# A change to a kernel

A Trainium2 kernel in raw Bass. Each change is traced through the code before it is run; then its result is given, and at the end why.

## The inputs

From the reference program:

~~~python
D_MODEL = 1024
BATCH = 1
SEQ = 512
DEPTH = 2
RET_HEADS = 4
RET_DK = 128
RET_DV = 128
FOX_HEADS = 8
FOX_DH = 64
D_FF = 2816
CHUNK = 128
Q_BLOCK = 128
ROPE_BASE = 10000.0
EPS = 1e-6
RET_QK = RET_HEADS * RET_DK
RET_V = RET_HEADS * RET_DV
FOX_W = FOX_HEADS * FOX_DH
IN_SPLITS = (RET_QK, RET_QK, RET_V, RET_V, FOX_W, FOX_W, FOX_W, FOX_HEADS, D_MODEL, D_MODEL)
IN_COLS = sum(IN_SPLITS)
BLOCK = 128
NORM_EPS = 1e-6
SWA_WINDOW = 128
SWA_HEADS = 4
SWA_KV_HEADS = 2
SWA_HEAD_DIM = 64
CONV_WIDTH = 256
CONV_K = 3
MLA_HEADS = 4
MLA_Q_RANK = 256
MLA_KV_RANK = 128
MLA_NOPE_DIM = 64
MLA_ROPE_DIM = 32
MLA_V_DIM = 64
ROPE_THETA = 10000.0
SB_HEADS = 4
SB_HEAD_DIM = 64
GROUP_WIDTH = 256
N_GROUPS = 4
D_MIX = GROUP_WIDTH * N_GROUPS
A_Q = SWA_HEADS * SWA_HEAD_DIM
A_KV = SWA_KV_HEADS * SWA_HEAD_DIM
SB_W = SB_HEADS * SB_HEAD_DIM
D_IN = int(sum(IN_SIZES))
SPLIT_IDX = [int(v) for v in np.cumsum(IN_SIZES)[:-1]]
_drawn_inputs = setup_inputs
def setup_inputs(seed=0):
    out = dict(first_inputs(seed))
    for name, value in second_inputs(seed + 1).items():
        if name != "x":
            out[name + "_2"] = value
    return out
def setup_inputs(seed=0):
    import zlib
    import numpy as np
    out = dict(_drawn_inputs(seed))
    spreads = {}
    factors = {'ret_norm': 3.362,
     'norm_ffn2': 2.733,
     'attn_sinks_2': 8.0,
     'conv_b_2': 8.0,
     'mla_q_norm_2': 5.922,
     'mla_kv_norm_2': 3.596}
    for name, (base, spread) in spreads.items():
        noise = np.random.default_rng([zlib.crc32(name.encode()), seed]).standard_normal(out[name].shape)
        drawn = base * np.exp(spread * noise) if base else spread * noise
        out[name] = __import__('jax').numpy.asarray(drawn.astype(out[name].dtype))
    for name, factor in factors.items():
        out[name] = (out[name] * factor).astype(out[name].dtype)
    return out
~~~

## The kernel

This version passes the check below. Parts that the changes do not touch are left out, as marked.

~~~python
from contextlib import ExitStack
import numpy as np
import concourse.bass as bass
import concourse.mybir as mybir
F32 = mybir.dt.float32
F32R = mybir.dt.float32r
I32 = mybir.dt.int32
BF16 = mybir.dt.bfloat16
ALU = mybir.AluOpType
ACT = mybir.ActivationFunctionType
AX_X = mybir.AxisListType.X
P = 128
D, S, DEPTH, F = 1024, 512, 2, 2816
KD = D // P
TT = S // P
KF = F // P
RH, RDK = 4, 128
FH, FDH = 8, 64
FF_W = FDH + FH
FF_COLS = KD * FF_W + P - FF_W
MH, M_NOPE, M_ROPE, M_V, QR, KVR = 4, 64, 32, 64, 256, 128
MLA_K = 112
SWH, SDH = 4, 64
BH, BDH = 4, 64
# ... lines 25 to 31 left out
UNITS = 8
PANEL = UNITS * P
# ... lines 34 to 36 left out
KT_MAJOR = 16
# ... lines 38 to 52 left out
BT_AQ = BT_AK + 1
BT_UQ = BT_AQ + 2
BT_DQ = BT_UQ + 1
BT_UKV = BT_DQ + 2
BT_DK = BT_UKV + 1
BT_CONV = BT_DK + 2
BT_GATE = BT_CONV + 6
BT_WOUT = BT_GATE + KD
LAYER2 = BT_WOUT + KD
SECOND = DEPTH * LAYER1
# ... lines 63 to 78 left out
READY = (0, 1, 4, 5, 6, 7, 2, 3)
class At:
# ... lines 81 to 89 left out
    def done(self, panels=1):
        return self.four * SLOTS + (self.more + panels)
# ... lines 92 to 96 left out
class Steps:
    def __init__(self, sem, *names, started=0):
        self.sem, self.names, self.n, self.started = sem, names, len(names), started
    def at(self, round_, name):
        return self.sem, round_ * self.n + (self.names.index(name) + 1 + self.started)
    def before(self, round_):
        return self.sem, round_ * self.n + self.started
def build(nc, stream, x_in, vec, const, decay, rope, ff_w, pos, rows, out):
    ctx = ExitStack()
    with ctx:
# ... lines 107 to 110 left out
        def sem(name):
            return ctx.enter_context(nc.semaphore(name))
        bank = [ctx.enter_context(nc.psum_tensor(f"bank{i}", [P, S], F32)) for i in range(8)]
# ... lines 114 to 136 left out
        ident, ones = cst[:, C_ID:C_ID + P], cst[:, C_ONE:C_ONE + P]
# ... lines 138 to 227 left out
        cgs = sb("cgs", [P, S], F32, qkv_mem)
# ... lines 229 to 235 left out
        ckh = sb("ckh", [P, S], F32R, lat_mem)
        ckl = sb("ckl", [P, S], F32R, lat_mem)
# ... lines 238 to 252 left out
        lsg = sb("lsg", [P, 2, 10 * P], F32, qkv_mem)
# ... lines 254 to 260 left out
        gsum = sb("gsum", [P, 4, TT], F32, qkv_mem)
# ... lines 262 to 275 left out
        ygh = sb("ygh", [P, KD, S], F32R, out_mem)
        ygl = sb("ygl", [P, KD, S], F32R, out_mem)
# ... lines 278 to 281 left out
        panel_done = sem("panel_done")
# ... lines 283 to 303 left out
        ffs = Steps(sem("forget_dve"), "H", "L", "Z", "ZB", "LF", "C")
        ffs_pe = Steps(sem("forget_pe"), "FF")
        ffs_act = Steps(sem("forget_act"), "ABS", "EXP", "LN")
        rg = Steps(sem("rg_dve"), "T", started=1)
        rg_act = Steps(sem("rg_act"), "S", started=1)
        ret_sc, ret_pv, ret_tr = (Steps(sem(f"ret_{k}_pe"), "P") for k in ("scores", "values", "turned"))
# ... lines 310 to 316 left out
        fx_s, fx_v = ([Steps(sem(f"fox_{k}_{e}_pe"), "P") for e in "ab"] for k in ("scores", "values"))
        fx_t = [Steps(sem(f"fox_turned_{e}_pe"), "T0", "T1", "T2") for e in "ab"]
        fx_y = Steps(sem("fox_out_pe"), "TR")
        fx_q = Steps(sem("fox_qk_dve"), "CA", "CB", "QA", "QB", "KA", "KB")
        fx_m = [Steps(sem(f"fox_max_{e}_dve"), "M", "N") for e in "ab"]
        fx_o = [Steps(sem(f"fox_values_{e}_dve"), "E", "R", "O") for e in "ab"]
# ... lines 323 to 326 left out
        mrg_d = Steps(sem("merge_dve"), "G", "R", "F", "M", "L")
# ... lines 328 to 331 left out
        lat_pe = Steps(sem("latent_pe"), "COL", "BC")
        lat = Steps(sem("latent_dve"), "SUM", "I", "GQ", "GK", "N0", "N1", "L0", "NK", "L1", "LK")
# ... lines 334 to 339 stand in the diff
        mla_sc = Steps(sem("mla_scores_pe"), "SC")
        mla_mx = Steps(sem("mla_max_dve"), "M", "N")
        mla_ex = Steps(sem("mla_exp_act"), "X")
        mla_pe = Steps(sem("mla_values_pe"), "T0", "T1", "T2", "V")
        mla_dve = Steps(sem("mla_values_dve"), "E", "R", "O")
        mla_ev = Steps(sem("mla_values_act"), "E0", "E2")
        swa_sc = Steps(sem("swa_scores_pe"), "SC")
        swa_mx = Steps(sem("swa_max_dve"), "M", "S", "N")
        swa_ex = Steps(sem("swa_exp_act"), "X", "K")
        swa_pe = Steps(sem("swa_values_pe"), "T0", "T1", "V")
        swa_dve = Steps(sem("swa_values_dve"), "E", "Q", "R", "O")
# ... lines 351 to 355 left out
        sb_dve = Steps(sem("stick_values_dve"), "T")
        sb_act = Steps(sem("stick_values_act"), "P", "O")
        gn_pe = Steps(sem("group_pe"), "COL", "T0", "T1", "T2", "BC")
        gn = Steps(sem("group_dve"), "SUM", "I0", "C", "N0", "N1", "I1", "N2", "DG", "B0", "B1")
        gn_act = Steps(sem("group_act"), "S1", "Q0", "Q1", "S0", "D0", "S2", "D1")
        gate_in = Steps(sem("gate_in_dve"), "G")
# ... lines 362 to 366 left out
        x_tr = Steps(sem("x_turned_pe"), "T")
        x_tok = Steps(sem("x_turned_act"), "E")
        rows_in = sem("rows_in")
        out_pe = Steps(sem("out_pe"), "T0", "T1", "T2")
# ... lines 371 to 376 left out
        next_tr = Steps(sem("next_turned_pe"), "T")
# ... lines 378 to 390 left out
        OUT_BANKS = ((4, 5, 6, 7), (0, 1, 2, 3))
# ... lines 392 to 394 left out
        def rest_done(d):
            rest = KF - KT_MAJOR
# ... lines 397 to 418 left out
        def _(pe):
            def mm3(o, w, rhs_h, rhs_l, first, last):
                s, c = w
                pe.matmul(o, wh[:, s, c], rhs_h, start=first, stop=False)
                pe.matmul(o, wh[:, s, c], rhs_l, start=False, stop=False)
                return pe.matmul(o, wl[:, s, c], rhs_h, start=False, stop=last)
            def unit(u):
                return slice(u * P, (u + 1) * P)
            def panel_ready(at):
                pe.wait_ge(split_lo, at.done())
            def x_ready(n, d):
                pe.wait_ge(*prep.at(n * KD + d, "XL"))
            def col_panel(o, at):
                panel_ready(at)
                for k in range(KD):
                    last = mm3(o, (at.slot, unit(k)), xh[:, k, :], xl[:, k, :], k == 0, k == KD - 1)
                last.then_inc(panel_done, 1)
# ... lines 436 to 441 left out
            def chain_bc(n, b):
                pe.wait_ge(*chain.at(n, "DG"))
                pe.matmul(bank[b][:], ones, diag[:], start=True, stop=True).then_inc(chain_bc_pe.sem, 1)
# ... lines 445 to 472 left out
            def ffn_out(f, idx):
# ... lines 474 to 487 left out
                rest = KF - KT_MAJOR
# ... lines 489 to 525 left out
            def retention(l, idx):
                def head(h, first):
# ... lines 528 to 536 stand in the diff
                    pe.wait_ge(*ret.at(it, "KR"))
                    if not first:
# ... lines 539 to 545 left out
                    col_panel(bank[3][:], at + 3)
# ... lines 547 to 572 left out
            def fox_turn(it, b):
                pe.wait_ge(*fx_o[1].at(it, "O"))
# ... lines 575 to 577 left out
            def forgetting(l, idx):
                pairs = FH // 2
                def pair(t2, first, last_pair):
                    it = l * pairs + t2
                    at = idx + (t2 * 2 + 2)
                    def v(e):
                        return slice(t2 * P + e * FDH, t2 * P + (e + 1) * FDH)
                    col_panel(bank[0][:], at)
                    if not first:
# ... lines 587 to 592 stand in the diff
                        pe.wait_ge(*fx_l.at(it - 1, "YL"))
                    col_panel(bank[1][:], at + 1)
                    pe.wait_ge(*fx_x[1].at(it, "X"))
# ... lines 596 to 602 stand in the diff
                col_panel(bank[0][:], idx)
# ... lines 604 to 610 stand in the diff
                for t2 in range(1, pairs - 1):
                    pair(t2, False, False)
                pair(pairs - 1, False, True)
# ... lines 614 to 618 left out
            def merge(l, idx):
# ... lines 620 to 626 left out
                def tile(q, at, it):
# ... lines 628 to 632 left out
                    branch(f, (at + 1).slot, FH // 2, RH, yfh, yfl).then_inc(panel_done, 1)
                end = l * (FH // 2) + FH // 2 - 1
                for q in range(2):
# ... lines 636 to 641 left out
                    branch(f, slot, FH // 2, RH, yfh, yfl, None if q else lambda: pe.wait_ge(*fx_l.at(end, "YL")))\
# ... lines 643 to 713 left out
            def stick_after(m, h):
                pe.wait_ge(*sb_keep.at(m * BH + h, "K"))
# ... lines 716 to 727 left out
            def stick_values(m, h):
                pe.wait_ge(*sb_act.at(m * BH + h, "P"))
                for qt in range(TT):
                    for j in range(qt + 1):
                        at = STICK_AT[j] + (qt - j) * P
                        last = pe.matmul(bank[6][:, qt * BDH:(qt + 1) * BDH], lsg[:, h % 2, at:at + P],
# ... lines 734 to 736 left out
            def fill(m, c):
                it = m * 2
                gate0 = m * KD
# ... lines 740 to 746 stand in the diff
                q0 = At(0, SECOND + m * LAYER2)
                n = FINAL + 1 + m
# ... lines 749 to 770 left out
                if m == 0:
                    token_major(q0 + BT_TM, (4, 5, 6, 7), TM_COLS, lambda k: pe.wait_ge(*hyb_xl.at(k, "XL")),
# ... lines 773 to 794 left out
                pe.matmul(bank[6][:], ones, diag_k[:], start=True, stop=True).then_inc(lat_pe.sem, 1)
                pe.wait_ge(*pj.at(m, "Q1"))
                col_panel(bank[3][:], q0 + BT_AQ + 1)
                pe.wait_ge(*lat.at(m, "LK"))
                uq, ukv = (q0 + BT_UQ).slot, (q0 + BT_UKV).slot
                panel_ready(q0 + BT_UQ)
                for h in range(MH):
                    for k in range(2):
                        last = mm3(bank[4 + h][:], (uq, unit(2 * h + k)), cqh[:, k, :], cql[:, k, :], k == 0, k == 1)
                last.then_inc(panel_done, 1)
                for i, free in enumerate(("KV", "AK")):
                    pe.wait_ge(*pj.at(m, free))
                    col_panel(bank[i][:], q0 + BT_DQ + i)
# ... lines 808 to 814 stand in the diff
                    o = bank[4 + t // 2][:, (t % 2) * GROUP:(t % 2 + 1) * GROUP]
                    w = slice(MH * M_NOPE, MH * (M_NOPE + M_V))
                    tok = slice(t * P, (t + 1) * P)
                    pe.matmul(o, ckh[:, tok], wh[:, ukv, w], start=True, stop=False)
                    pe.matmul(o, ckl[:, tok], wh[:, ukv, w], start=False, stop=False)
                    pe.matmul(o, ckh[:, tok], wl[:, ukv, w], start=False, stop=True)
                pe.wait_ge(*mla.at(m, "R2"))
                for k in range(KD):
                    c = KR_AT + k * KR_W
                    last = mm3(bank[6][:], (ukv, slice(c, c + P)), xh[:, k, :], xl[:, k, :], k == 0, k == KD - 1)
                last.then_inc(panel_done, 1)
                for i in range(2):
                    pe.wait_ge(*kv_act.at(m, f"N{i}"))
# ... lines 828 to 831 left out
                for h in range(MH):
# ... lines 833 to 835 left out
                    if h:
                        pe.wait_ge(*mla_dve.at(it - 1, "O"))
# ... lines 838 to 843 left out
                for h in range(SWH):
# ... lines 845 to 857 left out
                    pe.wait_ge(*(swa_dve.at(it - 1, "O") if h else mla_dve.at(m * MH + MH - 1, "O")))
                    swa_values(m, h)
                    turn_x(batches[2])
                for h in range(BH):
                    it = m * BH + h
                    if h == 0:
                        fill(m, MH + SWH)
                        pe.wait_ge(*swa_dve.at(m * SWH + SWH - 1, "O"))
                        pe.wait_ge(*gate_in.at(m * KD + 1, "G"))
                    if h < BH - 1:
                        if h:
                            pe.wait_ge(*sb_dve.at(it - 1, "T"))
                        stick_scores(m, h + 1)
                    stick_after(m, h)
                    if h < BH - 1:
# ... lines 873 to 883 stand in the diff
                def turn(y, i):
                    pe.wait_ge(*gn.at(m, f"N{i}"))
                    for c in range(2):
                        for t in range(TT):
# ... lines 888 to 895 stand in the diff
                turn(y_sb, 2)
                def by_token(o, t, k, yh, yl, at, c, first, last):
                    tok = slice(t * P, (t + 1) * P)
                    pe.matmul(o, yh[:, k, tok], wh[:, at.slot, c], start=first, stop=False)
                    pe.matmul(o, yl[:, k, tok], wh[:, at.slot, c], start=False, stop=False)
                    return pe.matmul(o, yh[:, k, tok], wl[:, at.slot, c], start=False, stop=last)
                w0 = q0 + BT_WOUT
                pe.wait_ge(*gate_in.at(m * KD + KD - 1, "G"))
                for j, k in enumerate(READY):
                    at, c = w0 + j // 2, slice(j % 2 * S, (j % 2 + 1) * S)
# ... lines 906 to 912 left out
                    if j == 1:
                        pe.wait_ge(*gn.at(m, "DG"))
                        pe.wait_ge(*gate_y.at(m * KD + 2, "Y"))
                        pe.matmul(bank[0][:], ones, diag[:], start=True, stop=True).then_inc(gn_pe.sem, 1)
                pe.wait_ge(*gn.at(m, "B1"))
                pe.wait_ge(*gate_y.at(m * KD + 5, "Y"))
                def turn_next(t):
                    pe.wait_ge(*next_h.at(t, "H"))
                    for c in range(2):
                        for i in range(KD // 2):
                            d = c * (KD // 2) + i
# ... lines 924 to 946 stand in the diff
                        panel_ready(at)
                        c = slice(k % 2 * S, k % 2 * S + TM_COLS)
                        last = by_token(bank[4 + t][:, 0:TM_COLS], t, k, xh, xl, at, c, k == 0, k == KD - 1)
                        if t == TT - 1 and k % 2 == 1:
                            last.then_inc(panel_done, 1)
                    if turned:
                        turn_next(turned)
            with pe.Fori(0, DEPTH) as l:
# ... lines 955 to 970 left out
                for k in range(KD):
                    c = slice(k * FF_W, k * FF_W + P)
                    pe.matmul(bank[4][:], ffh[:, c], xh[:, k, :], start=k == 0, stop=False)
                    pe.matmul(bank[4][:], ffh[:, c], xl[:, k, :], start=False, stop=False)
                    last = pe.matmul(bank[4][:], ffl[:, c], xh[:, k, :], start=False, stop=k == KD - 1)
# ... lines 976 to 982 stand in the diff
                merge(l, p0 + AT_MERGE)
# ... lines 984 to 991 left out
        def _(act):
            def high(at, first=False):
                act.wait_ge(raw_in[at.raw], at.landed())
                if not first:
                    act.wait_ge(panel_done, at.done(1 - SLOTS))
# ... lines 997 to 1057 left out
            def fox_probs(it, e):
                act.wait_ge(*fx_m[e].at(it, "N"))
# ... lines 1060 to 1078 left out
            def forgetting(l, idx):
                pairs = FH // 2
# ... lines 1081 to 1100 left out
            def merge(l, idx):
                def tile(d, gate_at, out_at):
# ... lines 1103 to 1105 left out
                    act.wait_ge(*mrg_d.at(it, "G"))
# ... lines 1107 to 1123 left out
            def mla_probs(m, h):
                it = m * MH + h
                act.wait_ge(*mla_mx.at(it, "N"))
# ... lines 1127 to 1134 left out
            def swa_probs(m, h):
                it = m * SWH + h
                act.wait_ge(*swa_mx.at(it, "N"))
# ... lines 1138 to 1146 left out
            def stick_logs(m, h):
# ... lines 1148 to 1154 left out
                act.activation(buf, buf, ACT.Exp, scale=-1.0).then_inc(sb_ln.sem, 1)
                act.wait_ge(*sb_ln.at(it, "EX"))
                act.activation(buf, buf, ACT.Ln, bias=ones[:, 0:1]).then_inc(sb_ln.sem, 1)
            def hybrid(m):
                n = FINAL + 1 + m
                q0 = At(0, SECOND + m * LAYER2)
                def ahead(tile, tiles=1):
                    for i in range(tile, tile + tiles):
                        if q0.more + i + LEAD < N_PANELS:
                            high(q0 + i + LEAD)
# ... lines 1165 to 1180 left out
                for i, (name, dst) in enumerate((("N0", cqh[:, 0, :]), ("N1", cqh[:, 1, :]), ("NK", ckh[:]))):
                    act.wait_ge(*lat.at(m, name))
                    act.activation(dst, cn[:, i % 2, :], ACT.Copy).then_inc(lat_act.sem, 1)
                ahead(BT_AQ + 1, 2)
                act.wait_ge(panel_done, (q0 + BT_UQ).done())
                act.wait_ge(*mla.at(m, "Z"))
                for h in range(MH):
                    b = bank[4 + h]
                    act.activation(mq[0:M_NOPE, h, :], b[0:M_NOPE, :], ACT.Copy).then_inc(mla_act.sem, 1)
                    if h:
                        act.wait_ge(*mla.at(m, f"S{h - 1}"))
# ... lines 1192 to 1198 stand in the diff
                act.wait_ge(*mla.at(m, f"S{MH - 1}"))
                act.activation(kx[64:112, :], krs[0:KR_W, :], ACT.Copy).then_inc(kv_act.sem, 1)
# ... lines 1201 to 1225 left out
                def x_turned(batch):
                    if m or batch is None:
                        return
                    act.wait_ge(*x_tr.at(batch, "T"))
                    act.activation(xt[:, batch, :], bank[4][:], ACT.Copy).then_inc(x_tok.sem, 1)
                for h in range(SWH):
# ... lines 1232 to 1242 left out
                    if h == 0:
                        act.wait_ge(*mla_dve.at(m * MH + MH - 1, "O"))
                        group_squares(y_mla, 1)
                    elif h == 2:
                        act.wait_ge(*conv.at(m * 2 + 1, "Y"))
                        for i, dst in enumerate((cgs, cxs)):
                            act.activation(dst[:], y_conv[:, i, :], ACT.Square).then_inc(gn_act.sem, 1)
                ahead(BT_GATE + 2)
                stick_logs(m, 0)
                for h in range(BH):
                    it = m * BH + h
                    if h < BH - 1:
# ... lines 1255 to 1268 stand in the diff
                           .then_inc(gn_act.sem, 1)
                    act.wait_ge(*sb_pe.at(it, "V"))
                    act.activation(y_sb[:, :, h * BDH:(h + 1) * BDH],
                                   bank[6][:, 0:TT * BDH].rearrange("p (t c) -> p t c", c=BDH),
                                   ACT.Copy).then_inc(sb_act.sem, 1)
                act.wait_ge(*sb_act.at(m * BH + BH - 1, "O"))
                group_squares(y_sb, 2)
                act.wait_ge(*gn_act.at(m, "S2"))
                act.wait_ge(*gn.at(m, "C"))
                act.activation(gstd[:, 2:4, :], gsum[:, 2:4, :], ACT.Sqrt, bias=eps[:], scale=1.0 / GROUP)\
                   .then_inc(gn_act.sem, 1)
# ... lines 1280 to 1292 stand in the diff
                act.dma_start(g_post[:], rows[2 * m]).then_inc(rows_in, 16)
                if m < DEPTH - 1:
                    act.dma_start(g_next[:], rows[2 * m + 1]).then_inc(rows_in, 16)
                ahead(BT_WOUT, KD // 2 + 1)
                act.wait_ge(panel_done, (q0 + BT_WOUT).done(KD // 2))
                for t in range(TT):
                    last = act.activation(gates[:, t, :], bank[OUT_BANKS[0][t]][:], ACT.Square,
# ... lines 1300 to 1302 left out
                def out_std(t):
                    if t < TT - 1:
                        act.wait_ge(*out_pe.at(m, f"T{t}"))
                    else:
                        act.wait_ge(panel_done, (q0 + BT_WOUT).done(KD))
                    act.activation(gates[:, TT + t, :], bank[OUT_BANKS[1][t]][:], ACT.Square,
                                   accum_out=zsum[:, 1, t:t + 1]).then_inc(out_sq.sem, 1)
                    act.wait_ge(*out_rest.at(m, "B"))
                    act.wait_ge(*out_sq.at(m, f"Q{t}"))
                    act.activation(zstd[:, t:t + 1], zsum[:, 1, t:t + 1], ACT.Sqrt, bias=zrest[:, t:t + 1],
                                   scale=1.0 / D).then_inc(out_sd.sem, 1)
# ... lines 1314 to 1322 left out
                def next_high(t):
                    act.wait_ge(*next_tr.at(t, "T"))
                    for c in range(2):
                        act.activation(xh[:, c * (KD // 2):(c + 1) * (KD // 2), t * P:(t + 1) * P],
                                       bank[OUT_BANKS[c][t]][:].rearrange("p (d c) -> p d c", c=P), ACT.Copy)\
                           .then_inc(next_hi.sem, 1)
                if m == DEPTH - 1:
                    for t in range(TT):
                        out_std(t)
                    return
                out_std(0)
                next_std(0)
# ... lines 1335 to 1350 stand in the diff
            high(At(0, 0), True)
            squares(0, lambda d: d in (1, 6) and high(At(0, 1 + d // 4), True))
# ... lines 1353 to 1360 left out
            with act.Fori(0, DEPTH) as l:
# ... lines 1362 to 1372 left out
                for h in range(RH):
                    high(p0 + AT_RG + h + LEAD)
                    act.wait_ge(*rg.at(l * RH + h, "T"))
# ... lines 1376 to 1379 left out
                act.activation(fa[0:FF_W], fa[0:FF_W], ACT.Exp, scale=-1.0).then_inc(ffs_act.sem, 1)
                act.wait_ge(*ffs_act.at(l, "EXP"))
                act.activation(fa[0:FF_W], fa[0:FF_W], ACT.Ln, bias=ones[0:FF_W, 0:1]).then_inc(ffs_act.sem, 1)
# ... lines 1383 to 1398 left out
        def _(dve):
            def low(at):
                dve.wait_ge(split_hi, at.done())
# ... lines 1402 to 1440 left out
            def ffn_in(f, n, idx, first_banks):
                def pair(j, a, b, at, first=False):
# ... lines 1443 to 1445 left out
                    dve.wait_ge(panel_done, at.done(2))
# ... lines 1447 to 1461 left out
            def ffn_out(f, n, idx):
# ... lines 1463 to 1465 left out
                rest = KF - KT_MAJOR
                steps = 0
                for d in range(KD):
                    done = (d + 1) * rest
                    if done % UNITS == 0:
                        dve.wait_ge(panel_done, (idx + KT_MAJOR).done(done // UNITS))
# ... lines 1472 to 1493 left out
            def retention(l, idx):
# ... lines 1495 to 1502 left out
                def head(h, first):
                    it = l * RH + h
                    at = idx.fours(h)
                    if first:
                        dve.wait_ge(*rg_act.before((l + 1) * RH))
                    else:
                        ret_norm(it - 1)
                    dve.wait_ge(panel_done, at.done())
# ... lines 1511 to 1515 left out
                    dve.wait_ge(panel_done, at.done(2))
# ... lines 1517 to 1519 left out
                    dve.wait_ge(panel_done, at.done(3))
# ... lines 1521 to 1526 left out
                    dve.wait_ge(panel_done, at.done(4))
# ... lines 1528 to 1533 left out
            def fox_load(it, t2, at):
                for e, rows in enumerate((slice(FDH, FF_W), slice(0, FH))):
                    dve.tensor_scalar(fk[rows, e, :], cum[rows, :], cst[rows, t2 * 2 + C_HOT + e:t2 * 2 + C_HOT + e + 1],
                                      None, ALU.mult).then_inc(fx_q.sem, 1)
                for k, dst in enumerate((fq, fk)):
                    dve.wait_ge(panel_done, (at + k).done())
                    for e in range(2):
                        rows = slice(e * FDH, (e + 1) * FDH)
                        dve.tensor_tensor(dst[rows, e, :], bank[k][rows, :], rstd[rows, :], ALU.mult)\
                           .then_inc(fx_q.sem, 1)
# ... lines 1544 to 1573 left out
            def forgetting(l, idx):
                pairs = FH // 2
# ... lines 1576 to 1600 left out
            def merge(l, idx):
                def tile(d, q, gate_at, out_at):
                    it = l * KD + d
                    g, r, f = (bank[b] for b in ((0, 3, 4), (1, 6, 7))[q])
                    dve.wait_ge(panel_done, gate_at.done())
# ... lines 1606 to 1608 left out
                    dve.wait_ge(panel_done, out_at.done())
# ... lines 1610 to 1694 left out
            def hybrid(m):
                q0 = At(0, SECOND + m * LAYER2)
                n = FINAL + 1 + m
                def ahead(tile, tiles=1):
                    for i in range(tile, tile + tiles):
                        if q0.more + i + LEAD < N_PANELS:
                            low(q0 + i + LEAD)
# ... lines 1702 to 1711 left out
                dve.wait_ge(panel_done, (q0 + BT_TM).done(KD // 2))
# ... lines 1713 to 1720 left out
                for i, (dst, b) in enumerate(((cq[:, 0, :], 2), (cq[:, 1, :], 3), (ckv[:], 0))):
                    dve.wait_ge(panel_done, (q0 + BT_CQ + i).done())
# ... lines 1723 to 1726 left out
                dve.wait_ge(panel_done, (q0 + BT_AK).done())
# ... lines 1728 to 1734 left out
                dve.wait_ge(panel_done, (q0 + BT_AQ).done())
# ... lines 1736 to 1755 left out
                dve.wait_ge(panel_done, (q0 + BT_AQ).done(2))
                normed(aq[:, 1, :], bank[3][:], pj)
                ahead(BT_AQ + 1)
                R = ROPE_ROWS
                dve.memset(msw[R, :], 0.0).then_inc(mla.sem, 1)
                for h in range(MH):
                    dve.wait_ge(*mla_act.at(m, f"W{h}"))
                    if h:
                        dve.wait_ge(*mla.at(m, f"R{h - 1}"))
                    dve.tensor_tensor(t1[R, :], bank[4 + h][R, :], cos2[R, :], ALU.mult).then_inc(mla.sem, 1)
# ... lines 1766 to 1772 stand in the diff
                        dve.scalar_tensor_tensor(out=dq[:, i, :], in0=bank[i][:], scalar=BDH ** -0.5, in1=rstd[:],
                                                 op0=ALU.mult, op1=ALU.mult).then_inc(pj.sem, 1)
                    else:
                        dve.tensor_scalar(dq[:, i, :], bank[i][:], BDH ** -0.5, None, ALU.mult).then_inc(pj.sem, 1)
                    ahead(BT_DQ + i)
                dve.wait_ge(panel_done, (q0 + BT_UKV).done())
# ... lines 1779 to 1793 left out
                def conv_step(c):
                    i, j = c // 3, c % 3
                    it = m * 2 + i
                    dve.wait_ge(panel_done, (q0 + BT_CONV + c).done())
# ... lines 1798 to 1804 left out
                    elif j == 1:
                        normed(cxs[:], src, conv)
                        dve.wait_ge(*conv.at(it, "X"))
                        dve.tensor_tensor(cu[:, CONV_K - 1:], cgs[:], cxs[:], ALU.mult).then_inc(conv.sem, 1)
# ... lines 1809 to 1817 left out
                    else:
                        normed(cgs[:], src, conv)
                        dve.wait_ge(*conv.at(it, "G"))
                        dve.tensor_tensor(y_conv[:, i, :], cgs[:], cy[:], ALU.mult).then_inc(conv.sem, 1)
                    ahead(BT_CONV + c)
                def gate_load(g):
                    dve.wait_ge(panel_done, (q0 + BT_GATE + g).done())
                    normed(gates[:, g, :], bank[FILL_BANK[6 + g]][:], gate_in)
                    ahead(BT_GATE + g)
                for i in range(2):
                    dve.wait_ge(panel_done, (q0 + BT_DK + i).done())
                    normed(dk[:, i, :], bank[i][:], pj)
                    ahead(BT_DK + i)
                mla_max(m, 0)
# ... lines 1832 to 1848 left out
                for h in range(SWH):
# ... lines 1850 to 1867 left out
                    if h == SWH - 1:
                        dve.wait_ge(*gn_act.at(m, "Q1"))
                        dve.tensor_tensor(cgs[:], cgs[:], cxs[:], ALU.add).then_inc(gn.sem, 1)
                stick_log_sums(m, 0)
                gate_load(2)
                for h in range(BH):
                    dve.wait_ge(*sb_pe.at(m * BH + h, "A"))
                    for b, c, n_ in PIECES:
                        last = dve.tensor_tensor(lsg[:, h % 2, c:c + n_], lsg[:, h % 2, c:c + n_],
                                                 bank[STICK_BANKS[h % 2][b]][:, 0:n_], ALU.add)
                    last.then_inc(sb_dve.sem, 1)
                    if h < BH - 1:
                        stick_log_sums(m, h + 1)
                        gate_load(3 + h)
# ... lines 1882 to 1900 stand in the diff
                        dve.wait_ge(*gate_l.at(it - 2, "L"))
                    if d // 2 == 1:
                        if d == 2:
                            dve.wait_ge(*gn_pe.at(m, "BC"))
                            for c in range(2):
                                dve.scalar_tensor_tensor(out=y_conv[:, c, :], in0=y_conv[:, c, :],
                                                         scalar=vecs[:, bass.ds(m * KD + (V_GRP + 2 + c), 1)],
                                                         in1=bank[0][:], op0=ALU.mult, op1=ALU.mult)\
                                   .then_inc(gn.sem, 1)
                        dve.wait_ge(*gn.at(m, f"B{d - 2}"))
                        dve.tensor_tensor(yg[:, j % 2, :], y_conv[:, d - 2, :], gates[:, d, :], ALU.mult)\
                           .then_inc(gate_y.sem, 1)
                    else:
                        i = (0, None, 1, 2)[d // 2]
                        dve.wait_ge(*gate_s.at(m * KD + d, "S"))
                        dve.wait_ge(*gn_pe.at(m, f"T{i}"))
# ... lines 1917 to 1919 left out
                def gated_lo(j):
                    dve.wait_ge(*gate_h.at(m * KD + j, "H"))
                    dve.tensor_tensor(ygl[:, READY[j], :], yg[:, j % 2, :], ygh[:, READY[j], :].bitcast(F32),
# ... lines 1923 to 1925 left out
                for j in range(2, KD):
                    gated_lo(j - 2)
                    if j == 2:
                        gate_load(KD - 1)
                    gated(j)
                gated_lo(KD - 2)
                gated_lo(KD - 1)
                ahead(BT_WOUT, KD // 2 + 1)
                dve.wait_ge(*out_sq.at(m, "H"))
                dve.tensor_scalar(zrest[:], zsum[:, 0, :], 1.0 / D, EPS, ALU.mult, ALU.add).then_inc(out_rest.sem, 1)
                dve.wait_ge(rows_in, (3 if m else 2) * 16)
                def residual(t):
# ... lines 1938 to 1941 left out
                    if m < DEPTH - 1 and t >= 2:
                        dve.wait_ge(*next_tr.at(t - 2, "T"))
# ... lines 1944 to 1960 left out
                def next_low(t):
                    for c in range(2):
                        tiles, tok = slice(c * (KD // 2), (c + 1) * (KD // 2)), slice(t * P, (t + 1) * P)
                        dve.wait_ge(*next_hi.at(t, "AB"[c]))
                        dve.tensor_tensor(xl[:, tiles, tok],
                                          bank[OUT_BANKS[c][t]][:].rearrange("p (d c) -> p d c", c=P),
                                          xh[:, tiles, tok].bitcast(F32), ALU.subtract).then_inc(next_lo.sem, 1)
# ... lines 1968 to 1972 left out
                next_normed(0)
# ... lines 1974 to 1989 stand in the diff
            dve.wait_ge(vec_in, 16)
# ... lines 1991 to 2009 left out
            with dve.Fori(0, DEPTH) as l:
# ... lines 2011 to 2020 left out
                for dst, at, banks in ((v_ret, AT_RV, (4, 5, 6, 7)), (v_fox, AT_FV, (0, 1, 2, 3))):
                    dve.wait_ge(panel_done, (p0 + at).done(KD // 2))
# ... lines 2023 to 2033 left out
                for h in range(RH):
                    dve.wait_ge(panel_done, (p0 + AT_RG + h).done())
                    dve.wait_ge(*rg_act.before(l * RH + h))
# ... lines 2037 to 2044 left out
                dve.wait_ge(*ffs.at(l, "C"))
# ... lines 2046 to 2052 left out
                for d in range(KD):
                    dve.wait_ge(panel_done, (p0 + AT_WOUT + d).done())
# ... lines 2055 to 2114 left out
def out_panels(w):
    pairs = w.reshape(KD, P, 2, S)[list(READY)].reshape(KD // 2, 2, P, 2, S)
    return pairs.transpose(3, 0, 2, 1, 4).reshape(KD, P, PANEL)
def ffn_panels(w_in, w_out):
    both = w_in.reshape(2, KD // 2, P, 2, KF, P).transpose(4, 0, 2, 1, 3, 5).reshape(2 * KF, P, PANEL)
    whole = w_out[:KT_MAJOR * P].reshape(KT_MAJOR, P, PANEL)
    rest = w_out[KT_MAJOR * P:].reshape(KF - KT_MAJOR, P, KD, P).transpose(2, 0, 1, 3)
    rest = rest.reshape(-1, UNITS, P, P).transpose(0, 2, 1, 3).reshape(-1, P, PANEL)
# ... lines 2123 to 2136 left out
def second_layer(a, l):
# ... lines 2138 to 2149 left out
    ukv = a["mla_w_ukv_2"][l].reshape(KVR, MH, M_NOPE + M_V)
# ... lines 2151 to 2198 left out
~~~

## The check

Each version is built for the chip and then run in the instruction-level simulator with its race detector on. The run must end, and the outputs must be finite and agree with the reference within bounds. A version can fail by a data race, a semaphore race, a deadlock, NaN or inf, wrong values, a read of memory that it has not written, or a refusal by the build. The simulator fills memory that was never written with NaN and refuses most reads of bytes that still belong to an earlier tile.

## Change 1, to the kernel above

~~~diff
--- before.py
+++ after.py
@@ -334,6 +334,7 @@
         lat_act = Steps(sem("latent_act"), "S0", "S1", "SK", "DQ", "DK", "H0", "H1", "HK")
         mla = Steps(sem("mla_q_dve"), "Z", *[f"{w}{h}" for h in range(MH) for w in "CSR"])
         mla_act = Steps(sem("mla_q_act"), *[f"{w}{h}" for h in range(MH) for w in "PVW"])
+        nope_pe = Steps(sem("mla_keys_pe"), "N")
         kv = Steps(sem("mla_kv_dve"), "V0", "V1", "KS", "KC", "KM", "KR")
         kv_act = Steps(sem("mla_kv_act"), "N0", "N1", "N2", "N3", "X", "Y0", "Y1", "C1", "C2", "C3")
         conv = Steps(sem("conv_dve"), "C", "X", "U", "A", "B", "D", "G", "Y")
@@ -528,9 +529,11 @@
                     it = l * RH + h
                     at = idx.fours(h)
                     if first:
+                        pe.wait_ge(*rg.at(l * RH + RH - 2, "T"))
+                    col_panel(bank[0][:], at)
+                    if first:
                         pe.wait_ge(*rg.at(l * RH + RH - 1, "T"))
-                    col_panel(bank[0][:], at)
-                    if not first:
+                    else:
                         ret_turn(it - 1)
                     col_panel(bank[1][:], at + 1)
                     col_panel(bank[2][:], at + 2)
@@ -587,6 +590,7 @@
                         fox_turn(it - 1, 1)
                     pe.wait_ge(*fx_x[0].at(it, "X"))
                     transposes(fp[:, 0, :], fx_t[0].sem)
+                    pe.wait_ge(*fx_q.at(it, "KB"))
                     fox_scores(it, 1)
                     fox_values(it, 0, v)
                     if not first:
@@ -596,7 +600,7 @@
                     pe.wait_ge(*fx_o[0].at(it, "O"))
                     transposes(fp[:, 1, :], fx_t[1].sem)
                     if not last_pair:
-                        pe.wait_ge(*fx_q.at(it + 1, "KB"))
+                        pe.wait_ge(*fx_q.at(it + 1, "KA"))
                         fox_scores(it + 1, 0)
                     fox_values(it, 1, v)
                 pe.wait_ge(*ret.at(l * RH + RH - 1, "G1"))
@@ -604,7 +608,7 @@
                 ret_turn(l * RH + RH - 1)
                 col_panel(bank[1][:], idx + 1)
                 pe.wait_ge(*ret_y.at(l * RH + RH - 1, "Y"))
-                pe.wait_ge(*fx_q.at(l * pairs, "KB"))
+                pe.wait_ge(*fx_q.at(l * pairs, "KA"))
                 pe.wait_ge(mask_set, 2)
                 fox_scores(l * pairs, 0)
                 pair(0, True, False)
@@ -740,7 +744,7 @@
                 free = (pj.at(m, "E0"), pj.at(m, "E1"), conv.at(it, "C"), conv.at(it, "X"), conv.at(it, "G"),
                         conv.at(it + 1, "C"), conv.at(it + 1, "X"), conv.at(it + 1, "G"),
                         swa_dve.at(m * SWH + SWH - 1, "E"), gate_in.at(gate0 + 2, "G"), gate_in.at(gate0 + 3, "G"),
-                        gate_in.at(gate0 + 4, "G"), gn.at(m, "C"), sb_act.at(m * BH + BH - 1, "O"))
+                        gate_in.at(gate0 + 4, "G"), gate_in.at(gate0 + 5, "G"), sb_act.at(m * BH + BH - 1, "O"))
                 pe.wait_ge(*free[c])
                 col_panel(bank[FILL_BANK[c]][:], At(0, SECOND + m * LAYER2 + BT_CONV + c))
             def hybrid(m):
@@ -808,7 +812,8 @@
                 panel_ready(q0 + BT_UKV)
                 for h in (2, 3, 0, 1):
                     pe.wait_ge(*pj.at(m, ("D0", "D1", "A0", "A1")[h]))
-                    mm3(bank[h][:], (ukv, slice(h * M_NOPE, h * M_NOPE + P)), ckh[:], ckl[:], True, True)
+                    last = mm3(bank[h][:], (ukv, slice(h * M_NOPE, h * M_NOPE + P)), ckh[:], ckl[:], True, True)
+                last.then_inc(nope_pe.sem, 1)
                 for t in range(TT):
                     if t % 2 == 0:
                         pe.wait_ge(*mla.at(m, f"R{t // 2}"))
@@ -873,11 +878,12 @@
                         fill(m, MH + SWH + 1 + h)
                     else:
                         pe.wait_ge(*gn.at(m, "SUM"))
-                        pe.wait_ge(*gate_in.at(m * KD + KD - 3, "G"))
+                        pe.wait_ge(*sb_dve.at(m * BH + 2, "T"))
                         for t in range(TT):
-                            last = pe.matmul(bank[7][:, t:t + 1], cgs[:, t * P:(t + 1) * P], ones[:, 0:1],
+                            last = pe.matmul(bank[4][:, t:t + 1], cgs[:, t * P:(t + 1) * P], ones[:, 0:1],
                                              start=True, stop=True)
                         last.then_inc(gn_pe.sem, 1)
+                        fill(m, 12)
                     if h:
                         pe.wait_ge(*sb_act.at(it - 1, "O"))
                     stick_values(m, h)
@@ -888,8 +894,8 @@
                             last = pe.transpose(bank[GROUP_BANKS[i][c]][:, t * P:(t + 1) * P],
                                                 y[:, t, c * P:(c + 1) * P], ident)
                     last.then_inc(gn_pe.sem, 1)
-                fill(m, 12)
                 pe.wait_ge(*sb_dve.at(m * BH + BH - 1, "T"))
+                pe.wait_ge(*gn.at(m, "C"))
                 turn(y_swa, 0)
                 turn(y_mla, 1)
                 fill(m, 13)
@@ -924,23 +930,24 @@
                             last = pe.transpose(bank[OUT_BANKS[c][t]][:, i * P:(i + 1) * P],
                                                 hn[:, t % 2, d * P:(d + 1) * P], ident)
                     last.then_inc(next_tr.sem, 1)
-                for t in range(TT):
+                for group in (0,), (1,), (2, 3):
                     for j, k in enumerate(READY):
                         at, c = w0 + KD // 2 + j // 2, slice(j % 2 * S, (j % 2 + 1) * S)
-                        if t == 0 and j % 2 == 0:
+                        if group == (0,) and j % 2 == 0:
                             panel_ready(at)
-                        last = by_token(bank[OUT_BANKS[1][t]][:], t, k, ygh, ygl, at, c, j == 0, j == KD - 1)
+                        for t in group:
+                            last = by_token(bank[OUT_BANKS[1][t]][:], t, k, ygh, ygl, at, c, j == 0, j == KD - 1)
+                            if t < TT - 1 and j == KD - 1:
+                                last.then_inc(out_pe.sem, 1)
                         if t == TT - 1 and j % 2 == 1:
                             last.then_inc(panel_done, 1)
-                        if m < DEPTH - 1 and t >= 2 and j == KD // 2 - 1:
-                            turn_next(t - 2)
-                    if t < TT - 1:
-                        last.then_inc(out_pe.sem, 1)
+                        if m < DEPTH - 1 and t == TT - 1 and j in (1, 5):
+                            turn_next(j // 4)
                 if m == DEPTH - 1:
                     return
                 first, rest = range(KD // 2), range(KD // 2, KD)
-                for t, tiles, turned in ((0, first, 2), (1, first, None), (0, rest, None), (1, rest, 3),
-                                         (2, range(KD), None), (3, range(KD), None)):
+                for t, tiles, turned in ((0, first, None), (1, first, None), (0, rest, None), (1, rest, 2),
+                                         (2, range(KD), 3), (3, range(KD), None)):
                     pe.wait_ge(*next_lo.at(t, "B"))
                     for k in tiles:
                         at = q0 + LAYER2 + k // 2
@@ -976,7 +983,8 @@
                 last.then_inc(ffs_pe.sem, 1)
                 for h in range(RH):
                     pe.wait_ge(*tm.at(l, "FV3"))
-                    pe.wait_ge(*rg.before(l * RH + h - h % 2))
+                    if h >= 2:
+                        pe.wait_ge(*rg.at(l * RH + h - 2, "T"))
                     col_panel(bank[h % 2][:], p0 + AT_RG + h)
                 retention(l, p0 + AT_RET)
                 forgetting(l, p0 + AT_FOX)
@@ -1192,7 +1200,7 @@
                     act.activation(msw[64:80, :], b[96:112, :], ACT.Copy).then_inc(mla_act.sem, 1)
                     act.activation(msw[96:112, :], b[64:80, :], ACT.Copy).then_inc(mla_act.sem, 1)
                 ahead(BT_DQ, 3)
-                act.wait_ge(panel_done, (q0 + BT_UKV).done())
+                act.wait_ge(*nope_pe.at(m, "N"))
                 for h in range(MH):
                     act.activation(mk[0:M_NOPE, h, :], bank[h][0:M_NOPE, :], ACT.Copy).then_inc(kv_act.sem, 1)
                 act.wait_ge(*kv.at(m, "KS"))
@@ -1255,14 +1263,14 @@
                         if h:
                             act.wait_ge(*sb_pe.at(it - 1, "V"))
                         stick_logs(m, h + 1)
+                    act.wait_ge(*sb_dve.at(it, "T"))
+                    act.activation(lsg[:, h % 2, :], lsg[:, h % 2, :], ACT.Exp).then_inc(sb_act.sem, 1)
+                    if h < BH - 1:
+                        ahead(BT_GATE + 3 + h)
                     if h == 0:
                         act.wait_ge(*swa_dve.at(m * SWH + SWH - 1, "O"))
                         act.wait_ge(*gn_act.at(m, "S1"))
                         group_squares(y_swa, 0)
-                    if h < BH - 1:
-                        ahead(BT_GATE + 3 + h)
-                    act.wait_ge(*sb_dve.at(it, "T"))
-                    act.activation(lsg[:, h % 2, :], lsg[:, h % 2, :], ACT.Exp).then_inc(sb_act.sem, 1)
                     if h == BH - 1:
                         act.wait_ge(*gn_act.at(m, "S0"))
                         act.activation(gstd[:, 0:2, :], gsum[:, 0:2, :], ACT.Sqrt, bias=eps[:], scale=1.0 / GROUP)\
@@ -1280,13 +1288,16 @@
                 def gate_hi(j):
                     act.wait_ge(*gate_y.at(m * KD + j, "Y"))
                     act.activation(ygh[:, READY[j], :], yg[:, j % 2, :], ACT.Copy).then_inc(gate_h.sem, 1)
-                ahead(BT_GATE + KD - 2, 2)
                 for d in range(KD):
                     act.wait_ge(*gate_in.at(m * KD + d, "G"))
                     act.activation(gates[:, d, :], gates[:, d, :], ACT.Silu).then_inc(gate_s.sem, 1)
-                    if d == 3:
+                    if d == 1:
                         gate_hi(0)
                         gate_hi(1)
+                    elif d == 5:
+                        ahead(BT_GATE + KD - 2)
+                    elif d == 6:
+                        ahead(BT_GATE + KD - 1)
                 for j in range(2, KD):
                     gate_hi(j)
                 act.activation(root[:], eps[:], ACT.Sqrt).then_inc(sqrt_set, 1)
@@ -1335,16 +1346,14 @@
                 out_std(1)
                 next_high(0)
                 next_std(1)
+                ahead(BT_WOUT + 5, 2)
+                next_high(1)
                 out_std(2)
-                next_high(1)
-                ahead(BT_WOUT + 5)
+                out_std(3)
+                ahead(BT_WOUT + 7, 2)
                 next_std(2)
-                ahead(BT_WOUT + 6)
-                out_std(3)
                 next_high(2)
-                ahead(BT_WOUT + 7)
                 next_std(3)
-                ahead(BT_WOUT + 8)
                 next_high(3)
             act.wait_ge(memsets, 1)
             act.activation(start_a[:], eps[:], ACT.Copy).then_inc(rg_act.sem, 1)
@@ -1766,7 +1775,8 @@
                     dve.tensor_tensor(t2[R, :], msw[R, :], sin2[R, :], ALU.mult).then_inc(mla.sem, 1)
                     dve.wait_ge(*mla.at(m, f"S{h}"))
                     dve.tensor_tensor(mq[R, h, :], t1[R, :], t2[R, :], ALU.add).then_inc(mla.sem, 1)
-                ahead(BT_UQ)
+                    if h == 1:
+                        ahead(BT_UQ)
                 for i in range(2):
                     dve.wait_ge(panel_done, (q0 + BT_DQ + i).done())
                     if m == 0:
@@ -1882,19 +1892,19 @@
                 dve.wait_ge(*gn_act.at(m, "D0"))
                 dve.reciprocal(ginv[:, 0:2, :], gstd[:, 0:2, :]).then_inc(gn.sem, 1)
                 dve.wait_ge(*gn_pe.at(m, "COL"))
-                dve.tensor_copy(gsum[:, 3, :], bank[7][:, 0:TT]).then_inc(gn.sem, 1)
+                dve.tensor_copy(gsum[:, 3, :], bank[4][:, 0:TT]).then_inc(gn.sem, 1)
                 def group_scaled(y, i):
                     dve.tensor_tensor(y[:], y[:], ginv[:, i, :].rearrange("p (t c) -> p t c", c=1)
                                       .to_broadcast([P, TT, GROUP]), ALU.mult).then_inc(gn.sem, 1)
                 dve.wait_ge(*gn.at(m, "I0"))
                 group_scaled(y_swa, 0)
                 group_scaled(y_mla, 1)
+                gate_load(KD - 2)
                 dve.wait_ge(*gn_act.at(m, "D1"))
                 dve.reciprocal(ginv[:, 2:4, :], gstd[:, 2:4, :]).then_inc(gn.sem, 1)
                 dve.wait_ge(*gn.at(m, "I1"))
                 group_scaled(y_sb, 2)
                 diagonal(diag, ginv[:, 3, :], gn)
-                gate_load(KD - 2)
                 def gated(j):
                     d, it = READY[j], m * KD + j
                     if j >= 2:
@@ -1974,16 +1984,14 @@
                 residual(1)
                 next_low(0)
                 next_normed(1)
+                ahead(BT_WOUT + 5, 2)
+                next_low(1)
                 residual(2)
-                next_low(1)
-                ahead(BT_WOUT + 5)
+                ahead(BT_WOUT + 7, 2)
                 next_normed(2)
-                ahead(BT_WOUT + 6)
                 residual(3)
                 next_low(2)
-                ahead(BT_WOUT + 7)
                 next_normed(3)
-                ahead(BT_WOUT + 8)
                 next_low(3)
             dve.memset(eps[:], EPS).then_inc(memsets, 1)
             dve.memset(start_d[:, KD:KD + 1], 0.0).then_inc(rg.sem, 1)
~~~

### Trace

1. Hunks in order.
 a. New `nope_pe` Steps, one name "N".
 b. PE retention: the first head's bank 0 waits for `rg` "T" of head RH-2; the RH-1 wait moves behind panel 0.
 c. PE forgetting: `fx_q` "KB" waits become "KA" for element 0; a "KB" wait is added before `fox_scores(it, 1)`.
 d. `fill` free[12] changes from `gn` "C" to `gate_in` gate0+5.
 e. PE latent: the last `mm3` of the key loop increments `nope_pe`; ACT waits on it instead of `panel_done` UKV.
 f. The column sum moves from bank 7 to bank 4, waiting `sb_dve` m*BH+2; `fill(m, 12)` moves up; a `gn` "C" wait is added before the turns.
 g. Output loop regrouped; `turn_next` calls moved.
 h. RG loop waits on `rg`.
 i. ACT: Exp moved ahead of `group_squares`; `ahead` calls moved; tail reordered.
 j. DVE: `ahead(BT_UQ)` into h == 1; copy reads bank 4; `gate_load(KD-2)` moved earlier; tail reordered.

2. Semaphore `nope_pe`: n=1, started=0, so `at(m,"N")` is m+1. PE increments once per layer m, on the fourth `mm3`. The order is h = 2, 3, 0, 1, so `last` is bank 1's stop matmul. The skill page on TensorE states matmuls complete in program order, so the increment covers banks 0 to 3. ACT then copies `bank[h][0:M_NOPE]`. Does PE write these banks at the same time? The next PE work goes to banks 4, 5 and 6. The panel's own `panel_done` increment still follows, on bank 6's last matmul. The ACT wait dropped `panel_done` UKV; what else rested on it? The following ACT step waits `kv` "KS", which DVE produces after its own `panel_done` UKV wait. PE's later waits on `kv_act` "N0", "N1" remain. ACT `high` waits `panel_done` itself through `at.done(1 - SLOTS)`. Nothing falls open here.

3. RG loop: h = 0, 1 lose `rg.before(l*RH)`, which is l*4+1. For h = 2 and 3 the new wait is `rg.at(l*4+h-2,"T")` = l*4+h-2+1+1 = l*4+h. The old value for h=2 was `before(l*4+2)` = l*4+3, which is head 1's T; the new value is l*4+2, head 0's T, the last reader of bank 0. Head 3 waits for head 1's T, bank 1. For h = 0, 1 the previous readers of banks 0 and 1 are the token-major evictions: `for dst, at, banks in ((v_ret ... (4,5,6,7)), (v_fox ... (0,1,2,3)))`, and `pe.wait_ge(*tm.at(l, "FV3"))` stands. FV3 is the last name of that eviction on DVE, and earlier layers' rg steps precede it in DVE order. DVE is a strict FIFO; the evictions of banks 0 and 1 precede FV3. Whether the simulator needs completion of FV0 before FV3 is satisfied: the semaphore counts all of them. The wait closes it. Does "T" read the bank? `dve.wait_ge(panel_done, (p0+AT_RG+h).done()); dve.wait_ge(*rg_act.before(l*RH+h))` then the T op, lines left out; the passing code freed bank 0 for retention by head 3's T.

4. Retention first head: bank 0 was last filled by RG head 2, read by T of head 2; `rg.at(l*4+2,"T")` matches. Bank 1 was head 3's; the wait for RH-1 T precedes `col_panel(bank[1])`. Both closed.

5. Forgetting: `fx_q` names "CA","CB","QA","QB","KA","KB", increments in order from `fox_load`: fk rows for e=0,1, then fq e=0,1, then fk e=0,1. KA means CA, CB, QA, QB are also counted. `fox_scores(it, 0)` reads `fq[:,0]`, `fk[:,0]`. Suspicion: does PE write bank 0 or 1 while DVE's KB still reads bank 1 rows 64:128? After `fox_scores(l*pairs,0)`, `pair(0,True,False)` does `col_panel(bank[0], idx+2)`. Bank 0's readers are QA and QB, counted by KA. `col_panel(bank[1], at+1)` comes later; between lies `pe.wait_ge(*fx_q.at(it,"KB"))` before `fox_scores(it,1)`, in the printed order ahead of the bank 1 panel. In a middle trip, `at(it+1,"KA")` at the end of pair it is followed by pair it+1 with panel bank 0 (freed), then `fox_turn(it, 1)` into bank 1 behind its `fx_o[1]` "O" wait, which DVE raises after `fox_load(it+1)`, then KB, then the bank 1 panel. In the last pair the lines before bank 0 are printed as unconditional, but whatever it loads, KB is waited in each pair. Does the score output use banks 0 or 1? Those lines are left out and unchanged. After the last pair, it=l*4+3, KB has been waited too, so merge is covered.

6. `fill` banks. `FILL_BANK` is not printed. DVE's `gate_load(g)` reads `FILL_BANK[6+g]`; fill c=6+g serves gate g. c=12 is gate 6, c=13 gate 7. free[8] is `swa_dve` E; free[9], [10], [11] are gate_in 2, 3, 4, and free[12] now gate_in 5. The fill list pattern: gate 2 is c=8, gate 3 c=9 waits gate 2, c=10 waits gate 3, c=11 waits gate 4, c=12 waits gate 5. A chain of the same bank, consistent with bank 7: the old column sum in bank 7 waited gate_in KD-3 = 5 and then fill 12 waited `gn` "C", the reader of that column. So bank 7 holds fills 8 to 12, and gate 5 is its last reader. With the column moved to bank 4, gate 5 is the right wait.

7. Bank 4 for the column sum. Who uses bank 4? `STICK_BANKS[h % 2]` holds scores and after-sums. Head 3 (odd) and head 1 share a set; heads 0 and 2 the other. The wait is `sb_dve.at(m*4+2,"T")`, so head 2's set is read and free. Head 3's set is in use until T of head 3. Old `turn(y_swa,0)` waited for `sb_dve` 3's T. The author picks head 2's T, so bank 4 would be in the even set; `STICK_BANKS` is left out. Earlier ACT `x_turned` reads bank 4; those batches are before the stick. The constants are not printed, so the choice is not contradicted.

8. Then `gn` "C": order on DVE: SUM, I0, then C, N0, N1, I1, N2, DG, B0, B1. PE waits `gn` "C" before `turn`, which writes GROUP_BANKS possibly including bank 4. DVE's C needs `gn_act` "D0" and `gn_pe` "COL". D0 in ACT: at h==3 after `gn_act` "S0". PE issues COL then `fill(m,12)`, `stick_values(m,3)`, which waits `sb_act` P of h=3. ACT at h=3: `sb_dve` 3 T, Exp (P), then S0 wait, Sqrt D0. No cycle: DVE's T for head 3 needs `sb_pe` A, issued by `stick_after(m,3)` before COL. PE at h=3 COL waits `gn` SUM, produced at SWH-1 on DVE earlier. `fill(m,12)` waits gate_in 5: DVE `gate_load(3+h)` for h=0,1,2 gives gates 3, 4, 5, done before DVE head 3's A wait. Fill 11, gate 5, is `fill(m, MH+SWH+1+h)` with h=2, c=11. Fine.

9. Panel for fill 12 needs split halves: `panel_ready` waits `split_lo` of BT_GATE+6. `ahead(tile)` prepares tile + LEAD, so which `ahead` produces this depends on LEAD, left out. Old ACT `ahead(BT_GATE+KD-2, 2)` stood before the gate loop; ahead(6) and ahead(7) prepare panels 6+LEAD, 7+LEAD, reusing slots freed by `panel_done` one SLOTS back. Now at ACT d==5 after Silu of gate 5, and d==6 after Silu of gate 6.
 DVE: `gate_load(KD-2)` ends with `ahead(BT_GATE+6)`, which calls `low`, waiting `split_hi`. `split_hi` comes from ACT `high` at d==5. Now DVE issues it after N1, before `dve.wait_ge(gn_act D1)` and `group_scaled(y_sb,2)`. Does ACT reach d==5 without DVE's later steps?

10. ACT order: `group_squares(y_sb,2)`, wait S2, wait C, Sqrt D1 (inc), then the gate loop: d=0 gate_in 0 and Silu; d=1, then `gate_hi(0)`, `gate_hi(1)`, which wait `gate_y.at(m*8+0,"Y")` and +1. Those come from DVE `gated(0)`, `gated(1)`. 
11. Where does DVE issue `gated(0)`? `def gated(j)` stands after `gate_load(KD - 2)`, `dve.wait_ge(*gn_act.at(m, "D1"))`, the I1 wait and `diagonal(...)`, so every call is behind them on DVE's queue. `gate_load(KD - 2)` ends in `ahead(BT_GATE + g)`, whose `low(q0 + i + LEAD)` begins with `dve.wait_ge(split_hi, at.done())`, for panel BT_GATE + 6 + LEAD.
 Who raises `split_hi` for that panel? The ACT `high` for the same panel. ACT's calls are `ahead(BT_GATE + 2)`, then `BT_GATE + 3 + h` for h = 0, 1, 2, that is 3, 4, 5. Tile 6 is now only at `elif d == 5`. ACT and DVE use the same LEAD and the same N_PANELS test, so no earlier ACT line prepares it. The test holds for m = 0, with a whole second layer still to come.
 At d == 1 ACT stops at `act.wait_ge(*gate_y.at(m * KD + 0, "Y"))`. That Y comes from `gated(0)` on DVE, behind the blocked `low`. ACT needs DVE's `gated(0)`; DVE needs ACT's d == 5. Each waits for the other.

12. Could the old code have had the same loop? Its `ahead(BT_GATE + KD - 2, 2)` stood before the gate loop on ACT, so `split_hi` rose before any `gate_hi`. The move removed that. The cycle uses only printed waits and both queues are in order (the Trainium skill's PSUM page calls ScalarE and VectorE queues strict FIFO).

13. Remaining places, briefly. In the output loop, `turn_next(0)` and `turn_next(1)` at j = 1 and 5 of group (2, 3) follow T0 and T1. The ACT Exp move keeps its `sb_dve` T wait. DVE's bank 4 copy follows COL. None is reached before the cycle in layer m = 0.

14. Forecast: the fault met first is certain on every schedule. ACT halts in `gate_hi(0)` at d == 1 and DVE in `low` inside `gate_load(6)`, both in the first hybrid layer. PE then starves behind them. The unseen bank tables do not affect this, so the run should hang.

Verdict before the run: it deadlocks (chance of passing: 4 in 100).

### Result

The version deadlocked.

~~~text
DeadlockException: Deadlock detected!
simulate(): machine quiescent with 31 timeline(s) still parked — deadlock:
  core 0 I-11028: parked on SemWait { wait: SyncWait { sync_type: semaphore, id: 102, ant_name: Some("split_hi_act"), wait_mode: sem_ge_imm, wait_value: Some(416), wait_reg: None }, receive_overhead_ns: 7 }
  core 0 I-11663: parked on SemWait { wait: SyncWait { sync_type: semaphore, id: 96, ant_name: Some("barrier_Pool_Activation_PE_DVE_SP_gather"), wait_mode: sem_ge_imm, wait_value: Some(4), wait_reg: None }, receive_overhead_ns: 8 }
  core 0 I-11667: parked on SemWait { wait: SyncWait { sync_type: semaphore, id: 103, ant_name: Some("split_lo_dve"), wait_mode: sem_ge_reg, wait_value: None, wait_reg: Some("SP_tmp_66") }, receive_overhead_ns: 0 }
  core 0 I-4927: parked on SemWait { wait: SyncWait { sync_type: semaphore, id: 197, ant_name: Some("group_dve"), wait_mode: sem_ge_imm, wait_value: Some(7), wait_reg: None }, receive_overhead_ns: 29 }
[cut]
~~~

## Trying a fix

Step 11 found it. `split_hi_act` at 416 fits the `low` inside DVE's `gate_load(KD - 2)`; `group_dve` at 7 is layer 0's "N2", awaited by PE's `turn(y_sb, 2)`. ACT must prepare tile 6 before `gate_hi(0)`. The message is cut.

~~~diff
--- before.py
+++ after.py
@@ -1293,8 +1293,7 @@
                     act.activation(gates[:, d, :], gates[:, d, :], ACT.Silu).then_inc(gate_s.sem, 1)
                     if d == 1:
+                        ahead(BT_GATE + KD - 2)
                         gate_hi(0)
                         gate_hi(1)
-                    elif d == 5:
-                        ahead(BT_GATE + KD - 2)
                     elif d == 6:
                         ahead(BT_GATE + KD - 1)
~~~

ACT reaches d == 1 with only gates 0 and 1, "S2" and "C", so `low` for tile 6 gets its count and DVE goes on to `gated(0)`. Tile 7 can stay at d == 6: DVE raises `gate_in` for gate 6 before its own `low` for tile 7. The order of `high` calls is unchanged. Slot reuse looks safe, since `fill(m, 12)` precedes the last stick values. The main risk is the left-out bank tables behind bank 4, and the regrouped tail. Chance of passing: 84 in 100.

The patched version passed the check.

The run confirms that raising `split_hi` for tile 6's panel before `gate_hi(0)` cures the cycle, in the simulator and not on a chip. It gives up the later place at `d == 5`, so gates 2 to 5 follow that `high`; tile 7 keeps its place. The forecast's "with only gates 0 and 1" is too narrow: ACT also waits for `sb_pe` "V", `sb_act` "O" and what `high` waits for. Slot reuse rested on left-out constants. The regrouped tail and bank 4 passed, though not tested alone.

## Why change 1 failed

The deciding rule comes from the code's waits: two in-order queues hang when each waits for an increment that stands behind the other's wait. In the kernel before the change ACT's call stood ahead of the gate loop, so DVE's `gate_load(KD - 2)` ahead of every `gated` was safe. The skill's PSUM page calls the ScalarE and VectorE queues strict FIFO. A chip would hang too (not run).

The trace in hindsight. Step 11 decided it, prepared by steps 9 and 10, and step 12 named the protection that was lost. One sentence is false: step 13 ends "None is reached before the cycle in layer m = 0", but ACT's moved Exp and DVE's bank 4 copy both stand ahead of the cycle on their queues and run in m = 0. PE, parked at "N2", has already passed its `gn` "C" wait, which that copy raises. The forecast does not rest on it. Step 11's claim that the `N_PANELS` test holds for m = 0 rested on left-out constants. Steps 6 and 7 inferred bank 7 for fills 8 to 12 and an even set holding bank 4 from left-out tables. The patched version leaves those lines alone and passed, so these doubts close for the simulator. The trace named no second fault, and the run showed none.

To carry over. When a call that prepares a later panel is moved past a wait on one queue, find the other queue's wait on that panel and check whether the increment the first queue now waits for lies behind it.
